# A change to a kernel

A Trainium2 kernel in raw Bass. Each change is traced through the code before it is run; then its result is given, and at the end why.

## The inputs

From the reference program:

~~~python
D_MODEL = 1024
BATCH = 1
SEQ = 512
DEPTH = 2
DEC_BATCH = 8
DEC_SEQ = 1
PAST_LEN = 4096
PAGE_SIZE = 128
GLA_HEADS = 4
GLA_DK = 64
GLA_DV = 128
GLA_GATE_RANK = 16
GLA_TAU = 16.0
GLA_CHUNK = 64
SB_HEADS = 8
SB_HEAD_DIM = 64
SB_QBLOCK = 128
SB_BIAS_INIT = -8.0
N_MEM = 256
MEM_HEADS = 4
MEM_HEAD_DIM = 128
D_FF = 2816
FFN_CONV = 3
EPS = 1e-6
GLA_QK = GLA_HEADS * GLA_DK
GLA_VW = GLA_HEADS * GLA_DV
SB_W = SB_HEADS * SB_HEAD_DIM
MEM_WIDTH = MEM_HEADS * MEM_HEAD_DIM
TOKEN_WIDTH = 512
MIX_WIDTH = TOKEN_WIDTH + MEM_WIDTH
GLA_IN = 2 * GLA_QK + 2 * GLA_VW + GLA_GATE_RANK + MEM_WIDTH
SB_IN = 3 * SB_W + MEM_WIDTH
N_GLA_LAYERS = (DEPTH + 1) // 2
N_SB_LAYERS = DEPTH // 2
kernel_name = 'hybrid_gla_stickbreak_memxattn_convffn_step'
~~~

The reference program's inputs, by name, type and shape:

~~~text
x_prompt: float32 [1, 512, 1024]
x_sample: float32 [8, 1, 1024]
state_gla: float32 [1, 8, 4, 64, 128]
cache_sb_k: float32 [1, 320, 128, 8, 64]
cache_sb_v: float32 [1, 320, 128, 8, 64]
cache_mem_k: float32 [2, 8, 256, 4, 128]
cache_mem_v: float32 [2, 8, 256, 4, 128]
state_ffn_conv: float32 [2, 8, 2, 2816]
page_table: int32 [8, 32]
mem_prompt: float32 [1, 256, 1024]
norm_mix: float32 [2, 1024]
w_in_gla: float32 [1, 1024, 2064]
w_gate_up: float32 [1, 16, 256]
b_gate: float32 [1, 256]
gla_out_norm: float32 [1, 128]
w_in_sb: float32 [1, 1024, 2048]
sb_bias: float32 [1, 8]
mem_norm: float32 [2, 1024]
w_mem_kv: float32 [2, 1024, 1024]
mem_q_norm: float32 [2, 128]
mem_k_norm: float32 [2, 128]
w_out: float32 [2, 1024, 1024]
norm_ffn: float32 [2, 1024]
w_ffn_up: float32 [2, 1024, 5632]
ffn_conv_w: float32 [2, 3, 2816]
ffn_conv_b: float32 [2, 2816]
w_ffn_down: float32 [2, 2816, 1024]
~~~

## The kernel

This version passes the check below. Parts that the changes do not touch are left out, as marked.

~~~python
import numpy as np
import concourse.bass as bass
from concourse import mybir
from contextlib import ExitStack
F32 = mybir.dt.float32
F32R = mybir.dt.float32r
I32 = mybir.dt.int32
ACT = mybir.ActivationFunctionType
ALU = mybir.AluOpType
AX = mybir.AxisListType
P = 128
D = 1024
KD = D // P
SEQ, NB = 512, 8
TOK = SEQ + NB
HALF = TOK // 2
TT = SEQ // P
GR = 16
# ... lines 19 to 21 left out
NMEM, MT = 256, 2
SBH, SBD = 8, 64
PAGES, PAGE = 32, 128
DFF = 2816
NF = DFF // P
# ... lines 27 to 29 left out
MSC = float(P) ** -0.5
# ... lines 31 to 48 left out
class Steps:
    def __init__(self, eng, sem):
        self.eng, self.sem, self.n = eng, sem, 0
    def mark(self, ins):
        self.n += 1
        ins.then_inc(self.sem, 1)
        return self.n
    def link(self, ins):
        self.eng.wait_ge(self.sem, self.mark(ins))
class Bank:
    def __init__(self, number, full, free):
        self.b, self.full, self.free, self.n, self.m, self.at, self.uses = number, full, free, 0, 0, {}, {}
# ... lines 61 to 65 left out
    def put(self, eng, name):
        self.take(eng, name)
        self.m += 1
        self.at[name] = self.m
    def get(self, eng, name):
        eng.wait_ge(self.full, self.at[name])
    def read(self, eng, name):
        eng.wait_ge(self.free, self.uses[name])
# ... lines 74 to 89 left out
def build(nc, I, O):
    ctx = ExitStack()
    with ctx:
        def sb(name, shape, dt=F32):
            return ctx.enter_context(nc.sbuf_tensor(name, shape, dt))
        def sem(name):
            return ctx.enter_context(nc.semaphore(name))
# ... lines 97 to 100 left out
        xT = sb("xT", [P, KD, TOK])
# ... lines 102 to 112 left out
        scr = sb("scr", [P, 5120])
        rstd = sb("rstd", [P, 2, TOK])
        sq = sb("sq", [P, 2, TOK])
        memB = sb("memB", [P, 2048])
        ident = sb("ident", [P, P])
        ones = sb("ones", [P, P])
# ... lines 119 to 124 left out
        cv = sb("cv", [P, 232])
# ... lines 126 to 128 left out
        eps = sb("eps", [P, 1])
        sbb = sb("sbb", [P, SBH])
        knorm = sb("knorm", [P, 2, P])
        wgd = sb("wgd", [P, KD, GR])
        wgp = sb("wgp", [P, 2, KD, GR], F32R)
        wgu = sb("wgu", [GR, 256])
        pt = sb("pt", [1, NB * PAGES], I32)
        st = sb("st", [P, 104])
# ... lines 137 to 151 left out
        PS = ctx.enter_context(nc.psum_tensor("PS", [P, 8, 512], F32))
        PSf = PS[:, :, :].rearrange("p a b -> p (a b)")
        flat2 = lambda ap: ap.rearrange("p a b -> p (a b)")
# ... lines 155 to 158 left out
        c_mem = lambda l, k: cv[:, 32 + 8 * l + k:33 + 8 * l + k]
        c_bg = lambda j: cv[:, 48 + j:49 + j]
        c_on = cv[:, 50:51]
        c_qn = lambda l: cv[:, 51 + l:52 + l]
        NC1 = 53
        NCC = 4 * NF
        def c_conv(l, t, f):
            c = NC1 + l * NCC + t * NF + f
            return cv[:, c:c + 1]
        def conv_all(l, t):
            c = NC1 + l * NCC + t * NF
            return cv[:, c:c + NF].rearrange("p (f a) -> p f a", a=1).to_broadcast((P, NF, NB))
        memtok = scr[:, 0:2048].rearrange("p (t n) -> p t n", t=2)
# ... lines 172 to 177 stand in the diff
        mem_hi = Erf[:, 12 * TOK:12 * TOK + 2048].rearrange("p (k m) -> p k m", k=KD)
        mem_lo = Erf[:, 0:2048].rearrange("p (k m) -> p k m", k=KD)
        memH = scr[:, 0:2048].rearrange("p (k m) -> p k m", k=KD)
        memK = Ef[:, 10 * TOK:10 * TOK + 1024].rearrange("p (t n) -> p t n", t=MT)
        memKT = memB[:, 0:1024].rearrange("p (h m) -> p h m", h=4)
        memV = memB[:, 1024:2048].rearrange("p (t n) -> p t n", t=MT)
        memR1 = [Ef[:, o * TOK:o * TOK + 1024].rearrange("p (k m) -> p k m", k=4) for o in (6, 14)]
        mem_hi1 = [Erf[:, o * TOK:o * TOK + 1024].rearrange("p (k m) -> p k m", k=4) for o in (6, 0)]
        mem_lo1 = [Erf[:, o * TOK:o * TOK + 1024].rearrange("p (k m) -> p k m", k=4) for o in (14, 2)]
        def tail_row(l, q):
# ... lines 188 to 221 left out
        def s5(k):
            return scr[:, 3400 + 256 * k:3656 + 256 * k]
        zs, zb, lg, cs = (s5(k).rearrange("p (h g) -> p h g", h=SBH) for k in range(4))
        sp_s = s5(4).rearrange("p (h g) -> p h g", h=SBH)
        wsb = s5(5).rearrange("p (g c) -> p g c", c=32)
        pb = [scr[:, 1024 * p:1024 * p + 1024].rearrange("p (t m) -> p t m", t=4) for p in range(2)]
        pT = [scr[:, 2048 + 1024 * p:3072 + 1024 * p].rearrange("p (m n) -> p m n", m=2) for p in range(2)]
        pb0 = [Ef[:, 1024 * p:1024 * p + 1024].rearrange("p (t m) -> p t m", t=4) for p in range(2)]
        pT0 = [Ef[:, 12 * TOK + 1024 * p:12 * TOK + 1024 * p + 1024].rearrange("p (m n) -> p m n", m=2) for p in range(2)]
        ext = [scr[:, 522 * p:522 * p + 522] for p in range(2)]
        acc = [scr[:, 1044 + 520 * p:1564 + 520 * p] for p in range(2)]
        sg = [scr[:, 2084 + 520 * p:2604 + 520 * p] for p in range(2)]
        ytok = Ef[:, 0:4096].rearrange("p (t n) -> p t n", t=4)
        ystok = Ef[0:NB, 8 * TOK:8 * TOK + 1024]
# ... lines 236 to 241 stand in the diff
        sring = [t[:, s] for t in (kring, vring) for s in range(2)]
        w_in = [sem("w_in0"), sem("w_in1")]
        s_in = [sem(f"s_in{n}") for n in range(4)]
        s_free = [sem(f"s_free{n}") for n in range(4)]
# ... lines 246 to 252 stand in the diff
        mk_ok, mem_st, wg_hi_ok, wg_ok, mq_ok, ln_ok, eb_ok, ked_ok = (sem(n) for n in ("mk_ok", "mem_st", "wg_hi_ok", "wg_ok", "mq_ok", "ln_ok", "eb_ok", "ked_ok"))
        kee_ok, ke_ok, qk_ok, att_done, att_out, att_ok, kv_read, kv_done = (sem(n) for n in ("kee_ok", "ke_ok", "qk_ok", "att_done", "att_out", "att_ok", "kv_read", "kv_done"))
        st_ok, o_done, o_out, eg_ok, mixf_ok, mixhi_ok, sc_done, mx_ok = (sem(n) for n in ("st_ok", "o_done", "o_out", "eg_ok", "mixf_ok", "mixhi_ok", "sc_done", "mx_ok"))
        pe_ok, pn_ok, sbc_ok, po_done, pohi_ok, po_out, ga_ok, gc_ok = (sem(n) for n in ("pe_ok", "pn_ok", "sbc_ok", "po_done", "pohi_ok", "po_out", "ga_ok", "gc_ok"))
        ge_ok, acthi_ok, act_ok, tail_st, z_done, z_read, zl_ok, spr_ok = (sem(n) for n in ("ge_ok", "acthi_ok", "act_ok", "tail_st", "z_done", "z_read", "zl_ok", "spr_ok"))
        r_done, zr_ok, w_ok, sbo_done, sbhi_ok, kt_st = (sem(n) for n in ("r_done", "zr_ok", "w_ok", "sbo_done", "sbhi_ok", "kt_st"))
        y_st, state_st, s_rcopy, s_sum_done, s_ev, s_sq, s_r, s_h = (sem(n) for n in ("y_st", "state_st", "s_rcopy", "s_sum_done", "s_ev", "s_sq", "s_r", "s_h"))
# ... lines 260 to 266 stand in the diff
        def sums_bank(n):
            return 6 if n % 2 else 7
        def results_read(eng, n):
            eng.wait_ge(s_ev, (n + 1) // 2)
            if n >= 2:
                B6.read(eng, ("sum", n - 1 if n % 2 == 0 else n - 2))
        FULL, PROMPT = (0, TOK), (0, SEQ)
        HL_BASE = (0, 8, 12, 20, 28, 32)
        def width(cols):
            return cols[1]
        def cuts(cols):
            return [(0, 0, SEQ)] if cols == PROMPT else [(c, HALF * c, HALF) for c in range(2)]
# ... lines 279 to 321 left out
        kw = lambda ap2: ap2.rearrange("(k p) n -> p k n", p=P)
        wkv = [kw(I["w_mem_kv"][l]) for l in range(2)]
        wm = [kw(I["w_in_gla"][0]), kw(I["w_in_sb"][0])]
# ... lines 325 to 328 left out
        def panel(eng, g):
            l, j = g // PANELS, g % PANELS
            if g >= 2:
                eng.wait_ge(wlo_ok, 4 * (g - 1))
            w, arrived = wring[:, j % 2], w_in[j % 2]
            w512 = w.rearrange("p (k n) -> p k n", n=512)
            w256 = w.rearrange("p (k n) -> p k n", n=PCOL)
            if j < IN0:
                eng.dma_start(w512, wkv[l][:, 4 * (j % 2):4 * (j % 2) + 4, 512 * (j // 2):512 * (j // 2) + 512]).then_inc(arrived, 16)
            elif j < OUT0 and not VP[l] <= j < VP[l] + 2:
                c = GIN[l][j - IN0 - (2 if j > VP[l] else 0)]
                eng.dma_start(w256, wm[l][:, :, c:c + PCOL]).then_inc(arrived, 16)
            elif j < OUT0:
                k = 4 * (j - VP[l])
                eng.dma_start(w512, wm[l][:, k:k + 4, GV[l]:GV[l] + 512]).then_inc(arrived, 16)
            elif j < 16:
                c = PCOL * (j - OUT0)
                eng.dma_start(w256, wo[l][:, :, c:c + PCOL]).then_inc(arrived, 16)
            else:
                f0, nf, j0 = [c for c in CHUNKS if j >= c[2]][-1]
                if j < j0 + nf:
                    for c in range(2):
                        eng.dma_start(w256[:, :, P * c:P * c + P], wu[l][:, :, c, f0 + j - j0, :]).then_inc(arrived, 16)
                else:
                    c = PCOL * (j - j0 - nf)
                    eng.dma_start(w256[:, 0:nf, :], wd[l][:, f0:f0 + nf, c:c + PCOL]).then_inc(arrived, 16)
        block = ctx.enter_context(nc.Block())
        @block.tensor
        def _(pe):
            mm, tp = nc.tensor.matmul, nc.tensor.transpose
            class pl:
                sq = 0
                dense = [0, 0, 0, 0]
            def tr_unit(B, name, tiles):
                B.put(pe, name)
                for c, src in tiles:
                    k, m = src.shape[0], src.shape[1]
                    last = tp(PS[0:m, B.b, c:c + k], src, ident[0:k, 0:k])
                last.then_inc(B.full, 1)
            def norm_step(name, banks, k, nk, cols):
# ... lines 369 to 371 left out
                pe.wait_ge(sq_ok, pl.sq + 1)
# ... lines 373 to 376 left out
            def norm_sums(name, banks, nk, cols):
                for k in range(nk):
                    norm_step(name, banks, k, nk, cols)
            def bank_free(b):
                if pl.dense[b]:
                    pe.wait_ge(dense_free[b], pl.dense[b])
                pl.dense[b] += 1
            def dense(i, cols, b=None):
                b = dense_bank(i, cols) if b is None else b
                bank_free(b)
                if cols == FULL:
                    pe.wait_ge(dense_free[b + 1], pl.dense[b + 1])
# ... lines 389 to 838 left out
            def mem_prompt(l):
# ... lines 840 to 864 left out
            def out_projection(l, cols):
                pe.wait_ge(po_out, 4 * l + 3)
                if l:
                    pe.wait_ge(xlo_ok, 1)
# ... lines 869 to 883 left out
            def ffn(l, cols):
                i = 0
                for c, (f0, nf, j0) in enumerate(CHUNKS):
# ... lines 887 to 891 left out
                    for k in range(KD):
                        ready = (lambda k: pe.wait_ge(act_ok, NF * l + f0 + k + 1)) if k == 0 else None
                        fm_piece(l, j0 + nf + k // 2, k % 2, i, (act_hi, act_lo), 0, cols, ready)
                        i += 1
                        if k < 2:
                            q = 2 * c + k
                            pe.wait_ge(gc_ok, NF * l + min(4 * q + 4, NF))
# ... lines 899 to 905 left out
            def sb_prompt():
                pe.wait_ge(k_used, 64)
                pe.wait_ge(bom_ok, NB)
                for b in range(4):
                    pe.wait_ge(dense_free[b], pl.dense[b])
# ... lines 911 to 953 left out
                pe.wait_ge(B5.free, B5.n)
# ... lines 955 to 975 left out
            def mem_prompt_sb():
                mem_scores(1)
                pe.wait_ge(zr_ok, SBH)
                for a in range(4):
                    pe.wait_ge(pn_ok, 4 + a + 1)
                    for mt, B in ((0, B4), (1, B6)):
                        tr_unit(B, ("pT", 1, a, mt), [(P * t, pb[a % 2][:, t, P * mt:P * mt + P]) for t in range(TT)])
                    if a + 2 < 4:
                        mem_scores(a + 2)
                    pe.wait_ge(B4.free, B4.n)
                    pe.wait_ge(B6.free, B6.n)
                    if a:
                        pe.wait_ge(po_out, 4 + a)
                    for mt in range(MT):
# ... lines 990 to 1011 stand in the diff
            mem_prompt(0)
            cursor.pos = S_POS
            out_projection(0, PROMPT)
            ffn(0, PROMPT)
            mem_kv(1)
            in_projection()
            for _ in kv_steps:
                assert False
            sb_prompt()
# ... lines 1021 to 1023 left out
            for b in (0, 2):
                pe.wait_ge(dense_free[b], pl.dense[b])
# ... lines 1026 to 1031 left out
        def _(sp):
# ... lines 1033 to 1051 left out
            def sample_panel(r):
                s = r % 4
                if r >= 4:
                    sp.wait_ge(s_free[s], r // 4)
# ... lines 1056 to 1058 left out
                sp.dma_start(dst, src).then_inc(s_in[s], 16)
            def pages(cache, ring, arrived, n):
# ... lines 1061 to 1064 left out
                for jj in range(4):
                    page = numbers[3 - jj]
                    sp.dma_start(ring[:, n % 2, jj, :],
                                 I[cache][0, bass.ds(page, 1)].rearrange("a p h d -> (a p) (h d)")).then_inc(arrived[n % 2], 16)
            def k_pages(n):
                if n < 2:
                    sp.wait_ge(s_free[n], 18)
                else:
                    sp.wait_ge(k_used, n - 1)
                pages("cache_sb_k", kring, k_in, n)
            def v_pages(n):
                if n < 2:
                    sp.wait_ge(s_free[2 + n], 17)
# ... lines 1078 to 1099 stand in the diff
            sp.dma_start(sbb[:, :], I["sb_bias"].to_broadcast((P, SBH))).then_inc(bc_in, 16)
            sp.dma_start(pt[:, :], I["page_table"].rearrange("(a b) n -> a (b n)", a=1)).then_inc(pt_in, 16)
            r, kn, vn = 4, 0, 0
            for pos in range(S_POS + 100):
                while r < S_PANELS and sample_position(S_PANEL_STEP[r - 4]) <= pos:
                    sample_panel(r)
                    r += 1
                if pos == 0:
                    sp.wait_ge(memlo_ok, 1)
                    for hh_ in range(2):
                        for j in range(2):
                            sp.dma_start(SS[64 * hh_:64 * hh_ + 64, :, j, :],
                                         I["state_gla"][0, :, 2 * j + hh_].rearrange("b k v -> k b v")).then_inc(ss_in, 16)
                if pos == sample_position(18) + 1:
                    sp.wait_ge(s_SS, 1)
# ... lines 1115 to 1118 left out
                if pos == 28:
                    sp.wait_ge(st_ok, 1)
                    for hh_ in range(2):
                        for j in range(2):
                            sp.dma_start(O["gla_p"][0, 0, 2 * j + hh_], S[64 * hh_:64 * hh_ + 64, 7, j, :]).then_inc(state_st, 16)
                if pos == sample_position(84) + 1:
                    sp.wait_ge(pt_in, 16)
                    results_read(sp, 46)
                    sp.dma_start(O["sb_ks"][0].rearrange("b s h d -> (b s) (h d)"), kS).then_inc(s_st, 16)
                    sp.dma_start(O["sb_vs"][0].rearrange("b s h d -> (b s) (h d)"), vS[:, :]).then_inc(s_st, 16)
                if pos == S_POS + 57:
                    sp.wait_ge(piece_done, 80)
                    sp.wait_ge(memd_st, 16)
                    for a in range(2):
                        sp.dma_start(flat2(memR1[a]), memD[:, 1024 * a:1024 * a + 1024]).then_inc(memd_in, 16)
# ... lines 1134 to 1142 left out
            sp.wait_ge(s_st, 96)
            sp.wait_ge(state_st, 64)
        @block.gpsimd
        def _(pool):
            steps = Steps(pool, pool_step)
            gp = nc.gpsimd
            gp.memset(ident[:, :], 0.0).then_inc(pool_step, 1)
            gp.memset(ones[:, :], 1.0).then_inc(pool_step, 1)
            gp.memset(tri[:, :], 1.0).then_inc(pool_step, 1)
            gp.memset(keepp[:, :, :], 1.0).then_inc(pool_step, 1)
            gp.memset(eps[:, :], EPS).then_inc(pool_step, 1)
# ... lines 1154 to 1162 left out
            steps.link(af(out=ident[:, :], in_=ident[:, :], compare_op=ALU.not_equal, fill=1.0, base=0, pattern=[[-1, P]], channel_multiplier=1))
            gp.memset(st[:, 100:101], 0.0).then_inc(const_ok, 1)
            steps.link(af(out=tri[:, :], in_=tri[:, :], compare_op=ALU.is_ge, fill=0.0, base=0, pattern=[[-1, P]], channel_multiplier=1))
            steps.link(af(out=later[:, :], in_=later[:, :], compare_op=ALU.is_gt, fill=MASKED, base=0, pattern=[[1, P]], channel_multiplier=-1))
            steps.link(af(out=keepp[:, :, :], in_=keepp[:, :, :], compare_op=ALU.not_equal, fill=0.0, base=0, pattern=[[0, SBH], [1, PAGES]],
                          channel_multiplier=0))
            for j in range(4):
                steps.link(af(out=sel[:, :], in_=sel[:, :], compare_op=ALU.not_equal, fill=1.0, base=-(32 + 8) * j, pattern=[[-1, SBH]],
                              channel_multiplier=1))
                steps.link(af(out=selb[:, :], in_=selb[:, :], compare_op=ALU.not_equal, fill=1.0, base=-32 * j, pattern=[[-1, NB]],
                              channel_multiplier=1))
# ... lines 1174 to 1180 stand in the diff
                src, w = half_src(g // PANELS, g % PANELS, h)
                pool.wait_ge(whi_ok, n + 1)
                gp.tensor_tensor(part_as(n, 1, src, w), src, part_as(n, 0, src, w), ALU.subtract).then_inc(wlo_ok, 1)
            def gla_mask(h):
                pool.wait_ge(att_out, h + 1)
                steps.link(af(out=att[:, h], in_=att[:, h], compare_op=ALU.is_ge, fill=0.0, base=0,
                              pattern=[[0, TT], [1, P]], channel_multiplier=-1))
                a = att[:, h].rearrange("p t (c n) -> p t c n", c=2)
                af(out=a, in_=a, compare_op=ALU.is_ge, fill=0.0, base=0, pattern=[[0, TT], [-CH, 2], [0, CH]],
                   channel_multiplier=1).then_inc(att_ok, 1)
# ... lines 1191 to 1196 left out
            for g in range(2 * PANELS):
# ... lines 1198 to 1204 left out
                if j == 6:
                    pool.wait_ge(mk_ok, l + 1)
                    for b in (2, 3):
                        pool.wait_ge(dense_free[b], dense_uses(l, "mem", b))
                    pool.dma_start(O["mem_k"][l, 0].rearrange("(t p) h d -> p t (h d)", p=P), memK).then_inc(mem_st, 16)
                    pool.dma_start(O["mem_v"][l, 0].rearrange("(t p) h d -> p t (h d)", p=P), memV).then_inc(mem_st, 16)
                if j == 48:
# ... lines 1212 to 1215 left out
                    pool.dma_start(O["conv_s"][l, :, 0, :], I["state_ffn_conv"][l, :, 1, :]).then_inc(tail_st, 16)
# ... lines 1217 to 1234 left out
        def _(act):
            steps = Steps(act, act_step)
            fn = nc.scalar.activation
            class pl:
                sq = 0
                norm = 0
# ... lines 1241 to 1245 left out
            def copy(dst, src):
                return fn(dst, src, ACT.Copy)
            def split(n):
                g, h = n // 4, n % 4
                l, j = g // PANELS, g % PANELS
                if h == 0:
                    act.wait_ge(w_in[j % 2], w_ready(l, j))
                if n >= 2:
                    if n % 2 == 0:
                        act.wait_ge(half_done, n // 2)
                    else:
                        act.wait_ge(piece_done, (n - 1) // 2)
                src, w = half_src(l, j, h)
                copy(part_as(n, 0, src, w), src).then_inc(whi_ok, 1)
                if h == 1 and 2 <= g + 1 < 2 * PANELS:
                    panel(act, g + 1)
# ... lines 1262 to 1265 left out
            def square(src, w):
                if pl.sq >= 2:
                    act.wait_ge(sq_used, pl.sq - 1)
                fn(sq[:, pl.sq % 2, 0:w], src, ACT.Square).then_inc(sq_ok, 1)
                pl.sq += 1
            def norm_ready():
                if pl.norm >= 2:
                    act.wait_ge(*RSTD_USERS[pl.norm - 2])
                act.wait_ge(sq_used, pl.sq)
                tables(LNEXP)
            def rstd_of(name, n, banks, cols):
                norm_ready()
                for c, o, w in cols:
                    fn(rstd[:, pl.norm % 2, o:o + w], PS[:, banks[c].b, 0:w], ACT.Ln, scale=1.0 / n, bias=eps[:, 0:1]).then_inc(banks[c].free, 1)
                for B in banks:
                    B.read(act, ("norm",) + name)
                w = cols[-1][1] + cols[-1][2]
                fn(rstd[:, pl.norm % 2, 0:w], rstd[:, pl.norm % 2, 0:w], ACT.Exp, scale=-0.5).then_inc(rstd_ok, 1)
                pl.norm += 1
# ... lines 1285 to 1288 left out
            def memory_high(a):
                act.wait_ge(memh_ok, 2)
                copy(mem_hi1[a], memH[:, 4 * a:4 * a + 4, :]).then_inc(memhi_ok, 1)
            def abs_exp_ln(dst, src, done):
# ... lines 1293 to 1295 left out
                fn(dst, dst, ACT.Ln, bias=one).then_inc(done, 1)
            def samples():
# ... lines 1298 to 1303 left out
                def small_rstd(name, w, n):
                    tables(LNEXP)
                    B6.get(act, name)
                    fn(r_s[:, 0:w], PS[:, 6, 0:w], ACT.Ln, scale=1.0 / n, bias=eps[:, 0:1]).then_inc(B6.free, 1)
                    B6.read(act, name)
                    fn(r_s[:, 0:w], r_s[:, 0:w], ACT.Exp, scale=-0.5).then_inc(s_r, 1)
                def softmax(l):
                    B6.get(act, ("sT", l))
                    copy(s32[:, :], PS[0:32, 6, 0:NMEM]).then_inc(B6.free, 1)
                    act.wait_ge(s_smx_ok, l + 1)
                    tables(LNEXP)
                    fn(s32[:, :], s32[:, :], ACT.Exp, scale=MSC, bias=s_smx, accum_out=s_ssum).then_inc(s_sme, 1)
# ... lines 1316 to 1570 left out
            def mem_prompt(l):
                for h in range(4 + 1):
                    if h < 4:
                        act.wait_ge(mx_ok, 4 * l + h + 1)
                        tables(LNEXP)
                        for t in range(TT):
                            last = fn(pb0[h % 2][:, t, :], PS[:, 2 * (h % 2) + t // 2, 256 * (t % 2):256 * (t % 2) + 256], ACT.Exp,
                                      scale=MSC, bias=s_mx(h % 2)[:, t:t + 1], accum_out=s_sum(h % 2)[:, t:t + 1])
# ... lines 1579 to 1604 left out
            def ffn(l, cols):
# ... lines 1606 to 1609 left out
                for c, (f0, nf, j0) in enumerate(CHUNKS):
                    for f in range(f0, f0 + nf):
# ... lines 1612 to 1616 left out
                        fn(shaped(acc[p][:, 0:w], cols), bank, ACT.Identity, scale=c_conv(l, 2, f), bias=c_conv(l, 3, f)).then_inc(dense_free[b], 1)
# ... lines 1618 to 1623 left out
                        act.wait_ge(gc_ok, NF * l + f + 1)
                        if NF * l + f >= 2:
                            act.wait_ge(act_ok, NF * l + f - 1)
                        fn(sg[p][:, 0:w], acc[p][:, 0:w], ACT.Silu).then_inc(ge_ok, 1)
# ... lines 1628 to 1633 left out
                    for k in range(KD):
                        ahead(base + i)
                        if k == 0:
# ... lines 1637 to 1640 left out
                            copy(tail_row(l, q), PS[0:2 + NB, 5, 0:512]).then_inc(B5.free, 1)
# ... lines 1642 to 1653 left out
            def mem_exp(h):
# ... lines 1655 to 1657 left out
                for t in range(TT):
                    last = fn(pb[h % 2][:, t, :], PS[:, 2 * (h % 2) + t // 2, 256 * (t % 2):256 * (t % 2) + 256], ACT.Exp,
                              scale=MSC, bias=s_mx(h % 2)[:, t:t + 1], accum_out=s_sum(h % 2)[:, t:t + 1])
                last.then_inc(pe_ok, 1)
            def sb_prompt():
# ... lines 1663 to 1667 left out
                def key_rows(t):
                    B5.get(act, ("ktok", t))
                    copy(ktok[:, t, :], PS[:, 5, :]).then_inc(B5.free, 1)
# ... lines 1671 to 1677 left out
                for h in range(SBH):
# ... lines 1679 to 1685 left out
                    fn(sbw(h), sbz[h % 4], ACT.Exp).then_inc(w_ok, 1)
                mem_exp(0)
                outputs(3)
            def mem_prompt_sb():
                mem_exp(1)
                heads = PS[:, 7, 0:64].rearrange("p (j b c) -> p j b c", j=4, c=2)
                act.wait_ge(bf_done, NB)
                for c in range(2):
                    copy(hh[64 * c:64 * c + 64, 0:4, SEQ:TOK], heads[64 * c:64 * c + 64, :, :, c])
                copy(hh[:, 4:8, SEQ:TOK], mixS[:, 4:8, 0:NB]).then_inc(xhi_ok, 1)
                for a in range(4):
                    B4.get(act, ("pT", 1, a, 0))
                    copy(pT[a % 2][:, 0, :], PS[:, 4, :]).then_inc(B4.free, 1)
                    act.wait_ge(po_done, 4 + a + 1)
# ... lines 1700 to 1728 stand in the diff
            mix_gla()
            mem_prompt(0)
            q_column(0)
            out_projection(0, PROMPT)
            ffn(0, PROMPT)
            act.wait_ge(piece_done, 2 * PANELS)
            memory_high(1)
            mix_in()
            sb_constants()
            sb_prompt()
# ... lines 1739 to 1748 left out
        def _(dve):
            steps = Steps(dve, dve_step)
            link = steps.link
            v = nc.vector
            stt, tt, ts, copy = v.scalar_tensor_tensor, v.tensor_tensor, v.tensor_scalar, v.tensor_copy
            class pl:
                norm = 0
            def norm_split(stage, s, gains, cols, ks=range(KD)):
# ... lines 1757 to 1759 left out
                dve.wait_ge(rstd_ok, pl.norm)
                r = rstd[:, (pl.norm - 1) % 2, 0:w]
                def whole(k):
                    stt(htmp[k % 4][:, 0:w], xT[:, k, 0:w], gains(k), r, ALU.mult, ALU.mult).then_inc(htmp_ok, 1)
# ... lines 1764 to 1766 left out
                for k in ks:
                    dve.wait_ge(hhi_ok, KD * stage + k + 1)
                    tt(hl[:, k, 0:w], htmp[k % 4][:, 0:w], hh[:, k, 0:w], ALU.subtract).then_inc(hl_ok, 1)
# ... lines 1770 to 1780 left out
            small = lambda ap: ap.rearrange("p (k b) -> p k b", b=NB)
            gain8 = lambda c: cv[:, c:c + 8].rearrange("p (k a) -> p k a", a=1).to_broadcast((P, KD, NB))
            def sample_squares():
                link(tt(small(sq_s), xS, xS, ALU.mult))
                v.tensor_reduce(sq8, sq_s.rearrange("p (k b) -> p b k", b=NB), AX.X, ALU.add).then_inc(s_sq, 1)
# ... lines 1786 to 1790 left out
            def samples():
                def ev(n, dst, src=None):
# ... lines 1793 to 1795 left out
                    else:
                        copy(dst, small(PS[:, sums_bank(n), 0:2 * NB])).then_inc(B6.free if n % 2 else s_ev, 1)
                def ev_add(n, m):
                    dve.wait_ge(s_sum_done, n + 1)
                    x = xT[:, 2 * m:2 * m + 2, SEQ:TOK]
                    tt(x, x, small(PS[:, sums_bank(n), 0:2 * NB]), ALU.add).then_inc(B6.free if n % 2 else s_ev, 1)
# ... lines 1802 to 1804 left out
                def query_squares(n):
                    results_read(dve, n)
                    tt(small(sq_s[:, 0:32]), zS[:, 8:12, :], zS[:, 8:12, :], ALU.mult).then_inc(s_sq, 1)
                def query_norm(n, l):
                    dve.wait_ge(s_r, n)
                    stt(zS[:, 8:12, :], zS[:, 8:12, :], c_qn(l), small(r_s), ALU.mult, ALU.mult).then_inc(s_h, 1)
                def scores(l, g):
                    r = (5, 59)[l] + 2 * g
                    s = r % 4
                    for b in (2 * g, 2 * g + 1):
# ... lines 1815 to 1822 left out
                        tt(pr, sring[s][:, 2 * (b % 2):2 * (b % 2) + 2, :], PS[:, 6:7, :].to_broadcast((P, 2, 512)), ALU.mult).then_inc(B6.free, 1)
# ... lines 1824 to 1826 left out
                def softmax(l):
                    B6.read(dve, ("sT", l))
                    link(v.tensor_reduce(s_smx, s32[:, :], AX.X, ALU.max))
                    ts(s_smx, s_smx, -MSC, None, ALU.mult).then_inc(s_smx_ok, 1)
                    dve.wait_ge(s_sme, l + 1)
                    link(v.reciprocal(s_ssum, s_ssum))
                    ts(s32[:, :], s32[:, :], s_ssum, None, ALU.mult).then_inc(s_smn, 1)
                def probs(l):
                    B6.get(dve, ("sP", l))
                    copy(ps[:, :, :], PS[:, 6, 0:64].rearrange("p (m c) -> p m c", m=MT)).then_inc(B6.free, 1)
                def mem_heads(l):
                    B6.get(dve, ("sM", l))
                    copy(mixS[:, 4:8, 0:NB], small(PS[:, 6, 0:4 * NB])).then_inc(B6.free, 1)
                def outer(i):
                    B6.get(dve, ("outer", i))
                    if i == 0:
                        dve.wait_ge(ss_in, 64)
# ... lines 1844 to 1852 left out
                copy(gd_s, PS[0:GR, 6, 0:NB]).then_inc(B6.free, 1)
# ... lines 1854 to 1865 left out
                stt(la_s, lb_s, 0.0, la_s, ALU.min, ALU.subtract).then_inc(s_la, 1)
                yield
                dve.wait_ge(s_sum_done, 3)
                ts(zS[:, 0:2, :], small(PS[:, 7, 0:2 * NB]), GDK ** -0.5, None, ALU.mult).then_inc(s_ev, 1)
# ... lines 1870 to 2117 left out
            def mix_gla():
                for i in range(24):
# ... lines 2120 to 2126 left out
                    if i == 14:
                        tt(ch(ke), ch(lb)[:, :, :, CH - 1:CH].to_broadcast((P, 2, NCH, CH)), ch(lb), ALU.subtract).then_inc(ked_ok, 1)
# ... lines 2129 to 2139 left out
                    if i == 18:
                        B6.get(dve, ("keT", 1))
                        copy(keT[:, 1], PS[:, 6, :].rearrange("p (t n) -> p t n", t=TT)).then_inc(B6.free, 1)
# ... lines 2143 to 2163 left out
            def mem_prompt(l):
                def token_low(h):
                    dve.wait_ge(mixhi_ok, h + 1)
                    tt(hl[:, h, 0:SEQ], raw_o[:, h], hh[:, h, 0:SEQ], ALU.subtract).then_inc(hl_ok, 1)
                for h in range(4 + 1):
                    if h < 4:
# ... lines 2170 to 2172 left out
                        ts(m, m, -MSC, None, ALU.mult).then_inc(mx_ok, 1)
                        if l == 0:
                            pl.norm += 1
                            dve.wait_ge(rstd_ok, pl.norm)
# ... lines 2177 to 2185 left out
                    if h >= 1:
# ... lines 2187 to 2197 left out
                        tt(hl[:, 4 + a, 0:SEQ], PS[:, 2 * (a % 2), :], hh[:, 4 + a, 0:SEQ], ALU.subtract).then_inc(po_out, 1)
# ... lines 2199 to 2216 left out
            def ffn(l, cols):
                i, base, w = 0, 2 * PANELS * l + 32, cols[1]
                def act_low_of(f, f0):
                    dve.wait_ge(acthi_ok, NF * l + f + 1)
                    tt(act_lo[:, f - f0, 0:w], sg[f % 2][:, 0:w], act_hi[:, f - f0, 0:w], ALU.subtract).then_inc(act_ok, 1)
# ... lines 2222 to 2224 left out
                for c, (f0, nf, j0) in enumerate(CHUNKS):
                    for f in range(f0, f0 + nf):
                        p = f % 2
                        dve.wait_ge(ga_ok, NF * l + f + 1)
# ... lines 2229 to 2241 left out
                        dve.wait_ge(ge_ok, NF * l + f + 1)
# ... lines 2243 to 2250 left out
                    for k in range(KD):
                        if c == 2 and l == 0 and k == 0:
                            dve.wait_ge(memd_in, 32)
                            for q in range(KD):
                                last = ts(memH[:, q, :], memR1[q // 4][:, q % 4, :], c_mem(1, q), None, ALU.mult)
                            last.then_inc(memh_ok, 1)
                        add_piece(l, "ffn", base + i, i, k, cols)
                        if c == 2 and l == 0 and k == 1:
                            memory_low(0)
                        if k == 1:
                            q = 2 * c + 1
                            B5.get(dve, ("tail", l, q))
                            copy(tail_row(l, q), PS[0:2 + NB, 5, 0:512 if q < 5 else 256]).then_inc(B5.free, 1)
# ... lines 2264 to 2276 stand in the diff
                dve.wait_ge(memlo_ok, a + 2)
            def mem_max(h):
                dve.wait_ge(sc_done, 4 + h + 1)
                m = s_mx(h % 2)
                link(v.tensor_reduce(m, PS[:, 2 * (h % 2):2 * (h % 2) + 2, :].rearrange("p a (b m) -> p (a b) m", b=2), AX.X, ALU.max))
                ts(m, m, -MSC, None, ALU.mult).then_inc(mx_ok, 1)
            def mem_normalise(a):
                dve.wait_ge(pe_ok, 4 + a + 1)
                link(v.reciprocal(s_sum(a % 2), s_sum(a % 2)))
                for t in range(TT):
                    last = ts(pb[a % 2][:, t, :], pb[a % 2][:, t, :], s_sum(a % 2)[:, t:t + 1], None, ALU.mult)
                last.then_inc(pn_ok, 1)
            def sb_prompt():
# ... lines 2290 to 2292 left out
                def evict(h):
# ... lines 2294 to 2298 left out
                    ts(sbz[h % 4], PSf[:, 0:SBW], SBD ** -0.5, sbb[:, h:h + 1], ALU.mult, ALU.add).then_inc(z_read, 1)
# ... lines 2300 to 2308 left out
                def token_low(j):
                    dve.wait_ge(sbhi_ok, j + 1)
                    tt(hl[:, j, 0:SEQ], PS[:, 3, :], hh[:, j, 0:SEQ], ALU.subtract).then_inc(hl_ok, 1)
# ... lines 2312 to 2318 left out
                for h in range(SBH):
                    dve.wait_ge(r_done, h + 1)
                    tt(sbz[h % 4], sbz[h % 4], PSf[:, 2048:2048 + SBW], ALU.subtract).then_inc(zr_ok, 1)
# ... lines 2322 to 2329 left out
            def mem_prompt_sb():
# ... lines 2331 to 2333 left out
                for a in range(4):
                    B6.get(dve, ("pT", 1, a, 1))
                    copy(pT[a % 2][:, 1, :], PS[:, 6, :]).then_inc(B6.free, 1)
                    if a == 0:
                        dve.wait_ge(xhi_ok, 1)
                        heads = PS[:, 7, 0:64].rearrange("p (j b c) -> p j b c", j=4, c=2)
                        for c in range(2):
                            tt(hl[64 * c:64 * c + 64, 0:4, SEQ:TOK], heads[64 * c:64 * c + 64, :, :, c],
                               hh[64 * c:64 * c + 64, 0:4, SEQ:TOK], ALU.subtract)
                        tt(hl[:, 4:8, SEQ:TOK], mixS[:, 4:8, 0:NB], hh[:, 4:8, SEQ:TOK], ALU.subtract).then_inc(xlo_ok, 1)
                    if a + 1 < 4:
                        mem_normalise(a + 1)
                    if a + 2 < 4:
# ... lines 2347 to 2370 stand in the diff
            sample_taps(0)
            mix_gla()
            mem_prompt(0)
            out_projection(0, PROMPT)
            ffn(0, PROMPT)
            memory_low(1)
            for b in range(4):
                i = max(i for i in range(68) if i % 4 == b)
                dve.wait_ge(dense_free[b], dense_uses(0, "ffn", i))
            mix_in()
# ... lines 2381 to 2397 left out
def kernel(**inputs):
# ... lines 2399 to 2401 left out
    arrays, I, O = {}, {}, {}
    for name in INS:
        a = np.ascontiguousarray(inputs[name])
        arrays[name] = a
        I[name] = nc.dram_tensor(name, a.shape, mybir.dt.from_np(a.dtype), kind="ExternalInput").ap()
    for name, shape in OUTS:
        O[name] = nc.dram_tensor(name, shape, F32, kind="ExternalOutput").ap()
# ... lines 2409 to 2411 left out
~~~

## The check

Each version is built for the chip and then run in the instruction-level simulator with its race detector on. The run must end, and the outputs must be finite and agree with the reference within bounds. A version can fail by a data race, a semaphore race, a deadlock, NaN or inf, wrong values, a read of memory that it has not written, or a refusal by the build. The simulator fills memory that was never written with NaN and refuses most reads of bytes that still belong to an earlier tile.

## Change 1, to the kernel above

~~~diff
--- before.py
+++ after.py
@@ -172,6 +172,8 @@
         xs = scr[0:NB, 2048:3072]
         rows1 = scr[0:NC1, 3072:3200]
         rows2 = [scr[0:NCC, 3200 + 128 * l:3328 + 128 * l] for l in range(2)]
+        rdiag = scr[:, 4352:4864].rearrange("p (t n) -> p t n", t=TT)
+        sqtok = flat2(sq[:, :, :])[:, 0:D]
         xtok = Ef[:, 0:4096].rearrange("p (t n) -> p t n", t=4)
         prows = [h[0:2 * NB, 0:DFF] for h in (hhf, hlf)]
         memR = Ef[:, 8 * TOK:8 * TOK + 2048].rearrange("p (k m) -> p k m", k=KD)
@@ -236,6 +238,7 @@
         s_mx = lambda p: st[:, 8 * p:8 * p + 4]
         s_sum = lambda p: st[:, 16 + 8 * p:20 + 8 * p]
         s_kn = st[:, 32:40]
+        s_tok, r_tok = st[:, 80:86], st[:, 88:94]
         s_smx, s_ssum = st[0:32, 48:49], st[0:32, 49:50]
         one = ones[:, 0:1]
         tiles8 = lambda ap: ap.rearrange("p (k n) -> p k n", k=8)
@@ -246,7 +249,7 @@
         k_in = [sem("k_in0"), sem("k_in1")]
         v_in = [sem("v_in0"), sem("v_in1")]
         dense_free = [sem(f"dense_free{n}") for n in range(4)]
-        x_in, mem_in, row_in, bc_in, xs_in, gd_in, pt_in, ss_in = (sem(n) for n in ("x_in", "mem_in", "row_in", "bc_in", "xs_in", "gd_in", "pt_in", "ss_in"))
+        row_in, bc_in, xs_in, gd_in, pt_in, ss_in = (sem(n) for n in ("row_in", "bc_in", "xs_in", "gd_in", "pt_in", "ss_in"))
         k_used, v_used, const_ok, half_done, piece_done, whi_ok, wlo_ok, act_step = (sem(n) for n in ("k_used", "v_used", "const_ok", "half_done", "piece_done", "whi_ok", "wlo_ok", "act_step"))
         dve_step, pool_step, sq_ok, sq_used, rstd_ok, htmp_ok, hhi_ok, hl_ok = (sem(n) for n in ("dve_step", "pool_step", "sq_ok", "sq_used", "rstd_ok", "htmp_ok", "hhi_ok", "hl_ok"))
         memr_ok, memh_ok, memhi_ok, memlo_ok, memd_st, memd_in, kss_ok, kr_ok = (sem(n) for n in ("memr_ok", "memh_ok", "memhi_ok", "memlo_ok", "memd_st", "memd_in", "kss_ok", "kr_ok"))
@@ -260,7 +263,8 @@
         s_ln, s_la, s_e, s_kd, s_sc, s_smx_ok, s_sme, s_smn = (sem(n) for n in ("s_ln", "s_la", "s_e", "s_kd", "s_sc", "s_smx_ok", "s_sme", "s_smn"))
         s_SS, s_o_even, s_g, s_mix, s_acc, s_silu, s_act, s_st = (sem(n) for n in ("s_SS", "s_o_even", "s_g", "s_mix", "s_acc", "s_silu", "s_act", "s_st"))
         qcol_ok, bz_ok, bl_ok, bcs_ok, bzr_ok, bw_ok, bom_ok, bf_done = (sem(n) for n in ("qcol_ok", "bz_ok", "bl_ok", "bcs_ok", "bzr_ok", "bw_ok", "bom_ok", "bf_done"))
-        br_done, bq_done, xhi_ok, xlo_ok = (sem(n) for n in ("br_done", "bq_done", "xhi_ok", "xlo_ok"))
+        x_in, mem_in = ([sem(f"{name}{a}") for a in range(2)] for name in ("x_in", "mem_in"))
+        br_done, bq_done, xhi_ok, xlo_ok, tok_ok, diag_ok = (sem(n) for n in ("br_done", "bq_done", "xhi_ok", "xlo_ok", "tok_ok", "diag_ok"))
         B4, B5, B6 = (Bank(b, sem(f"full{b}"), sem(f"free{b}")) for b in (4, 5, 6))
         def rows_bank(n):
             return 4 if n % 2 else 5
@@ -990,22 +994,26 @@
                         last = mm(PS[:, 5, :], memV[:, mt, P * a:P * a + P], pT[a % 2][:, mt, :], start=(mt == 0), stop=(mt == MT - 1))
                     last.then_inc(po_done, 1)
             pe.wait_ge(const_ok, 1)
+            pe.wait_ge(memr_ok, 1)
+            for q in range(4):
+                tr_unit((B4, B6)[q % 2], ("mem", q), [(256 * a + P * t, memtok[:, t, P * (2 * q + a):P * (2 * q + a) + P])
+                                                      for a in range(2) for t in range(2)])
             pe.wait_ge(row_in, 12 * 16)
             tr_unit(B4, "cv", [(0, rows1), (NC1, rows2[0]), (NC1 + NCC, rows2[1])])
             pe.wait_ge(xs_in, 16)
             tr_unit(B6, "xs", [(NB * k, xs[:, P * k:P * k + P]) for k in range(KD)])
-            pe.wait_ge(mem_in, 16)
-            for q in range(4):
-                tr_unit((B4, B6)[q % 2], ("mem", q), [(256 * a + P * t, memtok[:, t, P * (2 * q + a):P * (2 * q + a) + P])
-                                                      for a in range(2) for t in range(2)])
             for l in range(2):
                 tr_unit((B4, B6)[l], ("prev", l), [(16 * f, prows[l][:, P * f:P * f + P]) for f in range(NF)])
-            norm_sums(("mem",), [B5], KD, [(0, 0, NMEM)])
-            pe.wait_ge(x_in, 16)
+            for a in range(2):
+                pe.wait_ge(x_in[a], 16)
             for k in range(KD):
                 tr_unit((B4, B6)[k % 2], ("x", k), [(P * t, xtok[:, t, P * k:P * k + P]) for t in range(TT)])
             pe.wait_ge(const_ok, 2)
-            norm_sums(("mix", 0), [B5], KD, cuts(PROMPT))
+            pe.wait_ge(diag_ok, 1)
+            B5.put(pe, "rstd")
+            for t in range(TT):
+                last = mm(PS[:, 5, P * t:P * t + P], ones[:, :], rdiag[:, t, :], start=True, stop=True)
+            last.then_inc(B5.full, 1)
             pe.wait_ge(B5.free, B5.n)
             mem_kv(0)
             in_projection_gla()
@@ -1078,22 +1086,18 @@
                 else:
                     sp.wait_ge(v_used, n - 1)
                 pages("cache_sb_v", vring, v_in, n)
-            for name, o, n in (("norm_mix", 0, 16), ("norm_ffn", 16, 16), ("mem_norm", 32, 16), ("b_gate", 48, 2),
-                               ("gla_out_norm", 50, 1), ("mem_q_norm", 51, 2)):
-                sp.dma_start(rows1[o:o + n, :], I[name].rearrange("l (k p) -> (l k) p", p=P)).then_inc(row_in, 16)
+            for t in range(MT):
+                sp.dma_start(memtok[:, t, :], I["mem_prompt"][0, P * t:P * t + P]).then_inc(mem_in[t], 16)
             sp.dma_start(xs, I["x_sample"].rearrange("b s n -> (b s) n")).then_inc(xs_in, 16)
-            sp.dma_start(memtok, I["mem_prompt"][0].rearrange("(t p) n -> p t n", p=P)).then_inc(mem_in, 16)
-            for l in range(2):
-                sp.dma_start(rows2[l][0:3 * NF, :], I["ffn_conv_w"][l].rearrange("t (f p) -> (t f) p", p=P)).then_inc(row_in, 16)
-                sp.dma_start(rows2[l][3 * NF:4 * NF, :], I["ffn_conv_b"][l].rearrange("(f p) -> f p", p=P)).then_inc(row_in, 16)
-                sp.dma_start(prows[l], I["state_ffn_conv"][l].rearrange("b t f -> (b t) f")).then_inc(row_in, 16)
-            sp.dma_start(xtok, I["x_prompt"][0].rearrange("(t p) n -> p t n", p=P)).then_inc(x_in, 16)
-            sp.dma_start(wgd[:, :, :], wm[0][:, :, 1536:1536 + GR]).then_inc(gd_in, 16)
-            sp.dma_start(wgu[:, :], I["w_gate_up"][0]).then_inc(gd_in, 16)
+            panel(sp, 0)
+            for a in range(2):
+                sp.dma_start(xtok[:, 2 * a:2 * a + 2, :],
+                             I["x_prompt"][0, 2 * P * a:2 * P * a + 2 * P].rearrange("(t p) n -> p t n", p=P)).then_inc(x_in[a], 16)
+            panel(sp, 1)
             for r in range(2):
                 sample_panel(r)
-            panel(sp, 0)
-            panel(sp, 1)
+            sp.dma_start(wgd[:, :, :], kw(I["w_in_gla"][0])[:, :, 1536:1536 + GR]).then_inc(gd_in, 16)
+            sp.dma_start(wgu[:, :], I["w_gate_up"][0]).then_inc(gd_in, 16)
             for r in range(2, 4):
                 sample_panel(r)
             sp.dma_start(knorm[:, :, :], I["mem_k_norm"].rearrange("(a l) d -> a l d", a=1).to_broadcast((P, 2, P))).then_inc(bc_in, 16)
@@ -1174,7 +1178,8 @@
             steps.link(af(out=selm[:, :, :, :], in_=selm[:, :, :, :], compare_op=ALU.not_equal, fill=1.0, base=0,
                           pattern=[[-1, 4], [-16, 2], [-36, 4]], channel_multiplier=1))
             gp.memset(st[:, 101:102], 0.0).then_inc(const_ok, 1)
-            pool.wait_ge(memr_ok, 1)
+            B4.read(pool, ("mem", 2))
+            B6.read(pool, ("mem", 3))
             pool.dma_start(memD, flat2(memR)).then_inc(memd_st, 16)
             def low_part(g, h):
                 n = 4 * g + h
@@ -1700,29 +1705,43 @@
                     copy(hh[:, 4 + a, 0:SEQ], PS[:, 5, :]).then_inc(pohi_ok, 1)
                     if a + 2 < 4:
                         mem_exp(a + 2)
+            for name, o, n in (("norm_mix", 0, 16), ("norm_ffn", 16, 16), ("mem_norm", 32, 16), ("b_gate", 48, 2),
+                               ("gla_out_norm", 50, 1), ("mem_q_norm", 51, 2)):
+                act.dma_start(rows1[o:o + n, :], I[name].rearrange("l (k p) -> (l k) p", p=P)).then_inc(row_in, 16)
+            for l in range(2):
+                act.dma_start(rows2[l][0:3 * NF, :], I["ffn_conv_w"][l].rearrange("t (f p) -> (t f) p", p=P)).then_inc(row_in, 16)
+                act.dma_start(rows2[l][3 * NF:4 * NF, :], I["ffn_conv_b"][l].rearrange("(f p) -> f p", p=P)).then_inc(row_in, 16)
+                act.dma_start(prows[l], I["state_ffn_conv"][l].rearrange("b t f -> (b t) f")).then_inc(row_in, 16)
             tables(LNEXP)
-            B4.get(act, "cv")
-            copy(cv[:, 0:NC1 + 2 * NCC], PS[:, 4, 0:NC1 + 2 * NCC]).then_inc(B4.free, 1)
+            def token_rstd(tok, n, o, arrived):
+                for t in range(n):
+                    act.wait_ge(arrived[2 * t // n], 16)
+                    steps.link(fn(sqtok, tok[:, t, :], ACT.Square, accum_out=s_tok[:, o + t:o + t + 1]))
+                steps.link(fn(r_tok[:, o:o + n], s_tok[:, o:o + n], ACT.Ln, scale=1.0 / D, bias=eps[:, 0:1]))
+                return fn(r_tok[:, o:o + n], r_tok[:, o:o + n], ACT.Exp, scale=-0.5)
+            act.wait_ge(const_ok, 1)
+            token_rstd(memtok, MT, 0, mem_in).then_inc(rstd_ok, 1)
+            pl.norm += 1
             for q in (0, 2):
                 B4.get(act, ("mem", q))
                 copy(memR[:, 2 * q:2 * q + 2, :], PS[:, 4, :].rearrange("p (a m) -> p a m", a=2)).then_inc(B4.free, 1)
+            B4.get(act, "cv")
+            copy(cv[:, 0:NC1 + 2 * NCC], PS[:, 4, 0:NC1 + 2 * NCC]).then_inc(B4.free, 1)
             B4.get(act, ("prev", 0))
             copy(flat2(prev[:, 0]), PS[:, 4, 0:2 * NB * NF]).then_inc(B4.free, 1)
-            for k in range(KD):
-                (B4, B6)[k // 2 % 2].read(act, ("mem", k // 2))
-                square(memR[:, k, :], NMEM)
-            rstd_of(("mem",), D, [B5], [(0, 0, NMEM)])
+            token_rstd(xtok, TT, MT, x_in).then_inc(tok_ok, 1)
+            split(0)
+            split(1)
             for k in range(0, KD, 2):
                 B4.get(act, ("x", k))
                 copy(xT[:, k, 0:SEQ], PS[:, 4, :]).then_inc(B4.free, 1)
-            split(0)
-            split(1)
-            for k in range(KD):
-                (B4, B6)[k % 2].read(act, ("x", k))
-                square(xT[:, k, 0:SEQ], SEQ)
             act.wait_ge(memh_ok, 1)
             copy(mem_hi, memH).then_inc(memhi_ok, 1)
-            rstd_of(("mix", 0), D, [B5], cuts(PROMPT))
+            B5.get(act, "rstd")
+            copy(rstd[:, 1, 0:SEQ], PS[:, 5, :]).then_inc(B5.free, 1)
+            B5.read(act, "rstd")
+            fn(st[:, 102:103], eps[:, 0:1], ACT.Copy).then_inc(rstd_ok, 1)
+            pl.norm += 1
             hi_split(0, PROMPT)
             act.wait_ge(gd_in, 32)
             copy(wgp[:, 0], wgd[:, :, :]).then_inc(wg_hi_ok, 1)
@@ -2264,13 +2283,6 @@
                         if l == 0:
                             at(S_POS + 8 + i)
                         i += 1
-            def memory_parts():
-                for k in range(KD):
-                    last = ts(memH[:, k, :], memR[:, k, :], c_mem(0, k), None, ALU.mult)
-                last.then_inc(memh_ok, 1)
-                dve.wait_ge(memhi_ok, 1)
-                tt(mem_lo, memH, mem_hi, ALU.subtract).then_inc(memlo_ok, 1)
-                dve.wait_ge(memlo_ok, 1)
             def memory_low(a):
                 dve.wait_ge(memhi_ok, a + 2)
                 tt(mem_lo1[a], memH[:, 4 * a:4 * a + 4, :], mem_hi1[a], ALU.subtract).then_inc(memlo_ok, 1)
@@ -2347,24 +2359,39 @@
                         mem_max(a + 2)
                     dve.wait_ge(pohi_ok, 4 + a + 1)
                     tt(hl[:, 4 + a, 0:SEQ], PS[:, 5, :], hh[:, 4 + a, 0:SEQ], ALU.subtract).then_inc(po_out, 1)
+            dve.wait_ge(rstd_ok, 1)
+            pl.norm += 1
+            for t in range(MT):
+                last = ts(memtok[:, t, :], memtok[:, t, :], r_tok[:, t:t + 1], None, ALU.mult)
+            last.then_inc(memr_ok, 1)
             dve.wait_ge(const_ok, 2)
-            B6.get(dve, "xs")
-            copy(xT[:, :, SEQ:TOK], small(PS[:, 6, 0:KD * NB])).then_inc(B6.free, 1)
             for q in (1, 3):
                 B6.get(dve, ("mem", q))
                 copy(memR[:, 2 * q:2 * q + 2, :], PS[:, 6, :].rearrange("p (a m) -> p a m", a=2)).then_inc(B6.free, 1)
+            B6.get(dve, "xs")
+            copy(xT[:, :, SEQ:TOK], small(PS[:, 6, 0:KD * NB])).then_inc(B6.free, 1)
+            B4.read(dve, ("mem", 2))
+            B6.read(dve, ("mem", 3))
+            B4.read(dve, "cv")
+            for k in range(KD):
+                last = ts(memH[:, k, :], memR[:, k, :], c_mem(0, k), None, ALU.mult)
+            last.then_inc(memh_ok, 1)
             B6.get(dve, ("prev", 1))
             copy(flat2(prev[:, 1]), PS[:, 6, 0:2 * NB * NF]).then_inc(B6.free, 1)
-            B6.read(dve, "xs")
-            sample_squares()
-            dve.wait_ge(rstd_ok, 1)
-            pl.norm += 1
-            tt(memR, memR, rstd[:, 0:1, 0:NMEM].to_broadcast((P, KD, NMEM)), ALU.mult).then_inc(memr_ok, 1)
+            dve.wait_ge(tok_ok, 1)
+            for t in range(TT):
+                last = ts(rdiag[:, t, :], ident[:, :], r_tok[:, MT + t:MT + t + 1], None, ALU.mult)
+            last.then_inc(diag_ok, 1)
             for k in range(1, KD, 2):
                 B6.get(dve, ("x", k))
                 copy(xT[:, k, 0:SEQ], PS[:, 6, :]).then_inc(B6.free, 1)
-            dve.wait_ge(memr_ok, 1)
-            memory_parts()
+            dve.wait_ge(memhi_ok, 1)
+            tt(mem_lo, memH, mem_hi, ALU.subtract).then_inc(memlo_ok, 1)
+            B6.read(dve, "xs")
+            sample_squares()
+            dve.wait_ge(memlo_ok, 1)
+            for k in range(0, KD, 2):
+                B4.read(dve, ("x", k))
             norm_split(0, 0, lambda k: c_mix(0, k), PROMPT)
             dve.wait_ge(wg_hi_ok, 1)
             tt(wgp[:, 1], wgd[:, :, :], wgp[:, 0], ALU.subtract).then_inc(wg_ok, 1)
~~~

### Trace

1. The hunks, in order.
   - Views: `rdiag` = scr columns 4352:4864, `sqtok` = the first 1024 of sq's 2·520 = 1040 columns, `s_tok` = st 80:86, `r_tok` = st 88:94.
   - Semaphores: `x_in` and `mem_in` become pairs; `tok_ok` and `diag_ok` are new.
   - PE: memory transposes come first, behind `memr_ok`. Both initial `norm_sums` go. Four `ones` × `rdiag` matmuls fill bank 5 as "rstd".
   - SP: memtok and xtok loads are split and reordered. The row loads move to ACT.
   - Pool: the memD store waits on B4 "mem",2 and B6 "mem",3.
   - ACT: `token_rstd`, a new copy order, `split(0)` and `split(1)` earlier, a copy into `rstd[:, 1]`.
   - DVE: memtok is scaled in place, memH is made earlier, `rdiag` is built, `memory_parts` is inlined, and new `B4.read` waits appear.

2. DMA counts. Row loads on ACT: 6 + 2·3 = 12, matching `row_in, 12 * 16`. `mem_in[t]` gets one 16 for each t. `arrived[2 * t // n]` gives 0,1 for n=2 and 0,0,1,1 for n=4; xtok half a holds tiles 2a and 2a+1. Each semaphore has one DMA, so 16 means all of it landed. `gd_in` still reaches 32. `kw(I["w_in_gla"][0])` equals `wm[0]`.

3. Is the memory rstd chain ordered? ACT waits `const_ok` 1. The old PE path to the eps reads also hung on `const_ok` 1, and the eps memset stands before it on Pool. Each Square is linked, so `sqtok` is rewritten only after completion and `s_tok` is complete before Ln. Ln is linked before Exp. Exp raises `rstd_ok` to 1, and DVE waits for that before the scaling by `r_tok[:, 0:1]` and `[:, 1:2]`. ACT's reads of memtok are then over. `memr_ok` rises on the second scaling; PE waits for it before transposing.

4. Bank orders. PE on B4: mem0, mem2, cv, prev0, x0, x2, x4, x6. ACT takes mem0, mem2, cv, prev0, x0… in the same order. PE on B6: mem1, mem3, xs, prev1, x1…; DVE takes mem1, mem3, xs, prev1, x1…. These agree.

5. Can the waits close a cycle? DVE's `B4.read(dve, "cv")` needs ACT's cv copy, which needs PE's cv, which needs mem2 evicted by ACT and the row DMAs issued at ACT's head. PE's xs and prev1 need only DVE steps before that. ACT's `token_rstd(xtok…)` needs DMAs only. `split(0)` needs panel 0, issued by SP with no wait since g<2; `split(1)` has g+1 = 1, so it issues no panel. DVE waits `tok_ok`, then raises `diag_ok` before evicting x1. PE needs x1 evicted before x3, and `diag_ok` after x7. ACT waits `memh_ok`, raised by DVE before `tok_ok` is needed. Every edge points backward.

6. Does memH overwrite memtok too soon? Both are scr 0:2048. DVE waits `B6.read(dve, ("mem", 3))`, which follows the last PE transpose of memtok, and its own memR writes are covered by the same wait. ACT's memR parts are covered by `B4.read(dve, ("mem", 2))`. The gains come after "cv". The memD store waits for the same two evictions and memR is no longer changed in place, so memD holds normalised memory as before.

7. `mem_lo` at Erf 0:2048 probably shares bytes with xtok (Ef 0:4096). DVE writes it after `B6.get(dve, ("x", 7))`, by which point PE has issued and finished all x transposes, since the Trainium skill's tensor page says matmuls complete in program order. ACT's Square reads of xtok ended before `tok_ok`, which DVE awaited. This overlap is ordered.

8. Is the rstd broadcast right? `rdiag[:, t]` is ident times r of token 128t+p; `const_ok` 2 orders ident. The ones product gives r[n] in every partition, columns 128t..128t+127. Each matmul has start=True, and the skill's PSUM page says that clears bits, not data, so the four column blocks survive. 512 fp32 columns fill exactly one bank. ACT copies into slot 1, waits through `B5.read`, then the dummy activation raises `rstd_ok` to 2. DVE's `pl.norm` was set to 1 by hand; if the left-out lines of `norm_split` add one, as its `rstd_ok, pl.norm` wait implies, slot (2−1)%2 = 1 is read.

9. Removed waits: the old squares made ACT wait for every x eviction, so `rstd_ok` 2 implied that xT was complete. What now covers xT? Even k: `B4.read(dve, ("x", k))` for 0, 2, 4, 6. Odd k were copied by DVE itself, and by the vector page the DRAIN does not make a same-engine read-after-write safe. `memlo_ok` is raised by the subtraction issued after the x7 copy and DVE waits for it; that queue is strict FIFO, so the x copies precede it. `sample_squares` reads xS after `B6.read(dve, "xs")`.

10. sq counters: PE and ACT both drop their 16 initial uses, so `sq_ok` and `sq_used` stay in step. sq is rewritten only by ACT after linked Squares. `pl.norm` on ACT still ends at 2 and `memr_ok` still counts 1; the list `RSTD_USERS` is left out.

11. Aliases: `rdiag` lies clear of memtok, xs, rows1 and rows2 (up to column 3456). It meets s5(3..5), which sound like later stick-breaking work. Does `sq_s` lie there, since `sample_squares` may overlap PE's read of `rdiag`? Its definition is left out, as are the rest of st's columns and the split buffers that are now written earlier. The st ranges shown (0:28, 32:40, 48:50, 100:102) avoid 80:94.

12. Legality: fp32 matmul, [P,1] fp32 scalars, and ACT's DMA queue are all ordinary. hh and hl overwrite prows only after the x transposes, later on PE than the prev transposes.

13. No fault follows from the printed lines. The riskiest access is `norm_split`'s read of xT now that the squares are gone; the `memlo_ok` wait and the four `B4.read` waits close it. What remains is the left-out buffer layout. The forecast is a pass.

Verdict before the run: it passes the check (chance of passing: 82 in 100).

### Result

The version passed the check. It also gave the right result on a Trainium2 chip.

## Why change 1 passed

A near version read memory that it had not written, or went out of bounds:

~~~text
RuntimeError: Attempt to read data for sbuf tensor st (id: 43) accessed memory that's uninitialized
~~~

From that version to this one:

~~~diff
--- before.py
+++ after.py
@@ -1741,5 +1741,5 @@
             copy(rstd[:, 1, 0:SEQ], PS[:, 5, :]).then_inc(B5.free, 1)
             B5.read(act, "rstd")
-            fn(st[:, 102:103], st[:, 102:103], ACT.Copy).then_inc(rstd_ok, 1)
+            fn(st[:, 102:103], eps[:, 0:1], ACT.Copy).then_inc(rstd_ok, 1)
             pl.norm += 1
             hi_split(0, PROMPT)
~~~

The easiest place to break is the activation that exists only to raise `rstd_ok` after the bank 5 copy. That copy's own increment goes to `B5.free`, so ACT waits with `B5.read(act, "rstd")` and then runs `fn(st[:, 102:103], eps[:, 0:1], ACT.Copy).then_inc(rstd_ok, 1)`. An instruction used as a signal still reads its operand.

The near version used `st[:, 102:103]` as source as well as destination. No printed line writes that column earlier: Pool's memsets fill 100:101 and 101:102, and the new `s_tok` and `r_tok` take 80:86 and 88:94. Its message names tensor `st` and "uninitialized", which fits the only line that differs. The deciding rule is the check's: a version can fail by a read of memory that it has not written, and an activation's float32 source counts as such a read even when its result is not used.

Here the source is `eps`, filled by `gp.memset(eps[:, :], EPS)`. That memset stands before Pool's first `const_ok` increment, and ACT's `act.wait_ge(const_ok, 1)` stands before `token_rstd`, whose Ln already takes `eps` as bias. This line now only writes column 102, and no printed line reads it.

The value copied does not matter; DVE uses the signal and reads `rstd[:, 1]`, which the earlier copy filled.

The trace in hindsight. The forecast was right. Steps 3, 5, 6 and 9 carried it: the chain through `memr_ok`, the acyclic waits, the reuse of scr 0:2048, and the xT waits that replace the removed squares. The omission is in step 8, which mentions "the dummy activation" without checking its source, and step 11's st ranges do not include column 102; step 3 ordered `eps` behind `const_ok` 1 only for Ln. Steps 7, 8, 10, 11 and 12 leaned on left-out lines: the base of Erf and Ef, `norm_split`, `RSTD_USERS`, `sq_s` and the other st columns, and when hh and hl are first written. The pass settles those doubts for the simulator; the chip run gave the right result.

To carry over. When a change adds an instruction only to raise a semaphore, check that its source operand was written earlier and that a wait orders that write, even though the result is never used.
